# A change to a kernel

A Trainium2 kernel in raw Bass. Each change is traced through the code before it is run; then its result is given, and at the end why.

## The inputs

From the reference program:

~~~python
D_MODEL = 1024
BATCH = 1
SEQ = 512
DEPTH = 2
DEC_BATCH = 1
DEC_SEQ = 64
PAST_LEN = 512
CHUNK = 64
N_A_LAYERS = DEPTH // 2
N_B_LAYERS = DEPTH - N_A_LAYERS
M_HEADS = 8
M_DV = D_MODEL // M_HEADS
M_DK = M_DV // 2
M_IN = 2 * M_HEADS * M_DK + 2 * D_MODEL + 2 * M_HEADS
A_HEADS = 8
A_DH = D_MODEL // (2 * A_HEADS)
N_BUCKETS = 32
MAX_DISTANCE = 128
Q_BLOCK = 128
D_FF = -(-8 * D_MODEL // (3 * 256)) * 256
EPS = 1e-6
NEG_BIG = -1e30
kernel_name = 'yoco_mlstm_diffattn_stream_step'
_drawn_inputs = setup_inputs
def setup_inputs(seed: int = 0) -> dict:
    key = jax.random.key(seed)
    ks = jax.random.split(key, 40)
    def nrm(k, shape, scale):
        return jax.random.normal(k, shape, jnp.float32) * scale
    def gain(k, shape):
        return 1.0 + nrm(k, shape, 0.02)
    fan = D_MODEL ** -0.5
    b_in = nrm(ks[12], (N_A_LAYERS, M_HEADS), 0.1)
    b_f = jnp.linspace(3.0, 6.0, M_HEADS, dtype=jnp.float32)[None, :] + nrm(ks[13], (N_A_LAYERS, M_HEADS), 0.1)
    return {
        'x_prompt': nrm(ks[0], (BATCH, SEQ, D_MODEL), 1.0),
        'x_sample': nrm(ks[1], (DEC_BATCH, DEC_SEQ, D_MODEL), 1.0),
        'c_prompt': nrm(ks[2], (BATCH, D_MODEL), 1.0),
        'c_sample': nrm(ks[3], (DEC_BATCH, D_MODEL), 1.0),
        'state_mlstm_C': nrm(ks[4], (N_A_LAYERS, DEC_BATCH, M_HEADS, M_DK, M_DV), 0.1),
        'state_mlstm_n': nrm(ks[5], (N_A_LAYERS, DEC_BATCH, M_HEADS, M_DK), 0.1),
        'state_mlstm_m': jax.random.uniform(ks[6], (N_A_LAYERS, DEC_BATCH, M_HEADS), jnp.float32, 0.0, 2.0),
        'cache_k': nrm(ks[7], (DEC_BATCH, PAST_LEN, A_HEADS, 2, A_DH), 1.0),
        'cache_v': nrm(ks[8], (DEC_BATCH, PAST_LEN, A_HEADS, 2 * A_DH), 1.0),
        'ada_w': nrm(ks[9], (DEPTH, D_MODEL, 6 * D_MODEL), 0.5 * fan),
        'ada_b': nrm(ks[10], (DEPTH, 6 * D_MODEL), 0.02),
        'norm_g': gain(ks[11], (DEPTH, 2, D_MODEL)),
        'mlstm_w_in': nrm(ks[14], (N_A_LAYERS, D_MODEL, M_IN), fan),
        'mlstm_b_gates': jnp.concatenate([b_in, b_f], axis=-1),
        'mlstm_head_g': gain(ks[15], (N_A_LAYERS, M_HEADS, M_DV)),
        'mlstm_w_out': nrm(ks[16], (N_A_LAYERS, D_MODEL, D_MODEL), fan),
        'kv_norm_g': gain(ks[17], (D_MODEL,)),
        'w_k': nrm(ks[18], (D_MODEL, D_MODEL), fan),
        'w_v': nrm(ks[19], (D_MODEL, D_MODEL), fan),
        'k_norm_g': gain(ks[20], (A_DH,)),
        'attn_w_q': nrm(ks[21], (N_B_LAYERS, D_MODEL, D_MODEL), fan),
        'q_norm_g': gain(ks[22], (N_B_LAYERS, A_DH)),
        'attn_lambda': nrm(ks[23], (N_B_LAYERS, 4, A_DH), 0.1),
        'attn_head_g': gain(ks[24], (N_B_LAYERS, 2 * A_DH)),
        'attn_w_o': nrm(ks[25], (N_B_LAYERS, D_MODEL, D_MODEL), fan),
        'rel_bias': nrm(ks[26], (N_BUCKETS, A_HEADS), 0.5),
        'ffn_w_gate': nrm(ks[27], (DEPTH, D_MODEL, D_FF), fan),
        'ffn_w_up': nrm(ks[28], (DEPTH, D_MODEL, D_FF), fan),
        'ffn_w_down': nrm(ks[29], (DEPTH, D_FF, D_MODEL), D_FF ** -0.5),
    }
def setup_inputs(seed=0):
    import zlib
    import numpy as np
    out = dict(_drawn_inputs(seed))
    spreads = {}
    factors = {'mlstm_head_g': 8.0,
     'kv_norm_g': 2.85,
     'k_norm_g': 2.943,
     'q_norm_g': 8.0,
     'attn_head_g': 99.202,
     'cache_v': 35.438}
    for name, (base, spread) in spreads.items():
        noise = np.random.default_rng([zlib.crc32(name.encode()), seed]).standard_normal(out[name].shape)
        drawn = base * np.exp(spread * noise) if base else spread * noise
        out[name] = __import__('jax').numpy.asarray(drawn.astype(out[name].dtype))
    for name, factor in factors.items():
        out[name] = (out[name] * factor).astype(out[name].dtype)
    return out
~~~

## The kernel

This version passes the check below. Parts that the changes do not touch are left out, as marked.

~~~python
import math
from contextlib import ExitStack
import numpy as np
import concourse.bass as bass
from concourse import mybir
F32 = mybir.dt.float32
F32R = mybir.dt.float32r
ALU = mybir.AluOpType
ACT = mybir.ActivationFunctionType
AX = mybir.AxisListType
P = 128
D = 1024
KT = D // P
TP, TS = 512, 64
T = TP + TS
HT = T // 2
# ... lines 17 to 23 left out
FH = FT // 2
MK = FH // 2
PAST = 512
EPS = 1e-6
# ... lines 28 to 53 left out
BUF = [0, 1, 0, 1, 0, 0, 1]
SHIFT = [0, 0, 1, 0, 1, 0, 1]
N_IN, N_FFN0, N_KV, N_FFN1 = range(4)
# ... lines 57 to 59 left out
OUT_PARTS = tuple((pair, part) for part in range(2) for pair in range(4))
# ... lines 61 to 68 left out
    def wait(self, but=0):
        self.eng.wait_ge(self.sem, self.turns + (self.n - but))
def loop(eng, count, body, steps=None, per_turn=0):
# ... lines 72 to 81 left out
        steps.n, steps.turns = start + per_turn * count, 0
def build(nc, x_in, cond, consts, small, oh_line, table, w_stream, w_down, ada_w, c0n_in, kcache, vcache,
          line_dram, y_out, cp_out, cs_out, m_out, k_out, vp_out, vs_out):
    with ExitStack() as ctx:
        sem = lambda name: ctx.enter_context(nc.semaphore(name))
        psum = ctx.enter_context(nc.psum_tensor("psum", [P, 8, 512], F32))
        base = -(-nc.sbuf_base // 32) * 32
        top = [base]
        def at(name, shape, offset, dt=F32):
# ... lines 91 to 101 left out
        raw = new("raw", [P, 2, FH * P])
        w_parts = [[new(f"w_{part}{s}", [P, FH, P], F32R) for part in ("hi", "lo")] for s in range(2)]
# ... lines 104 to 111 left out
        rstd = new("rstd", [P, T])
        tmp = new("tmp", [P, 6, T])
# ... lines 114 to 123 left out
        xr = at("xr", [P, KT, T], buf_at[1])
# ... lines 125 to 127 left out
        w_q1 = [at(f"w_q1_{part}", [P, KT, P], off + n * KT * P * 4, F32R) for n, part in enumerate(("hi", "lo"))]
# ... lines 129 to 186 left out
        mean_sq = cst[:, C_MEAN:C_MEAN + 1].broadcast_to([P, P])
        LAMC, VEC = tiny[:, 0:1], tiny[:, 1:2]
        halves = lambda bank, lo=0, n=HT: psum[:, bank:bank + 2, lo:lo + n]
        as2 = lambda ap: ap.rearrange("p (a b) -> p a b", a=2)
        def head_part(part, h, c0=0, c1=T):
# ... lines 192 to 194 left out
        mod_first = sem("mod_first")
# ... lines 196 to 202 left out
        raw_in = [sem(f"raw_in{s}") for s in range(2)]
        hi_split, lo_split = sem("hi_split"), sem("lo_split")
# ... lines 205 to 207 left out
        sq_ready, acc_done, ms_ready, ms_read, y0_ready, rstd_ready = (
            sem(n) for n in ("sq_ready", "acc_done", "ms_ready", "ms_read", "y0_ready", "rstd_ready"))
# ... lines 210 to 230 left out
        lam_dot, lam_exp, xr_ready = sem("lam_dot"), sem("lam_exp"), sem("xr_ready")
# ... lines 232 to 244 left out
        def w_block(d, name):
            if name in SUM_NO:
                return w_sum4[:, :, :] if name == "S4" else w_sum[:, SUM_NO[name] - 1]
            tiles = raw[:, (d + int(name[1]) - 1) % 2, :].rearrange("p (k c) -> p k c", c=P)
# ... lines 249 to 274 left out
        hv = rstd
        rcol = tiny[:, 120:125]
        zcol, ycol, tcol = tiny[:, 125:130], tiny[:, 130:135], tiny[:, 135:140]
        mx, nmx, den, rec = (tiny[:, c:c + 6].rearrange("p (g c) -> p g c", c=2) for c in (140, 146, 152, 158))
        lam4 = tiny[:, 164:168]
        EPSC = tiny[:, 170:171]
        qgs, ahg = tiny[:, 168:169], tiny[:, 169:170]
        shift_sb = tiny[:, 172:176].rearrange("p (s g) -> p s g", g=2)
# ... lines 283 to 288 stand in the diff
        block = ctx.enter_context(nc.Block())
        def wait_evac(eng, u0, i=0):
            if u0 // 2 > 0:
                eng.wait_ge(evac[u0 % 2], i + u0 // 2)
# ... lines 293 to 295 left out
        def _(sp):
            def load_unit(u0, i=0):
                src, blocks = (w_down, FH) if is_down(u0) else (w_stream, KT)
                if u0 >= 2:
                    sp.wait_ge(lo_split, i * 2 + (u0 - 1))
                sp.dma_start(raw[:, u0 % 2, 0:blocks * P], src[i * 2 + stream_index(u0)]).then_inc(raw_in[u0 % 2], 16)
# ... lines 302 to 306 left out
            def load_quad(q, parts):
# ... lines 308 to 311 left out
                for j in parts:
                    sp.dma_start(ada_quad[:, j].rearrange("p k c -> p (k c)"), ada_w[ADA_QUADS + 4 * q + j]).then_inc(quad_in, 16)
            def load_pairs(u0, pairs, ada0=None):
                def pair(i):
                    for j in range(2):
                        load_unit(u0 + j, i)
                        if ada0 is not None:
# ... lines 319 to 321 left out
            sp.dma_start(oh_sb[:, :], oh_line).then_inc(line_in, 16)
            sp.dma_start(tab_sb[:, :], table).then_inc(line_in, 16)
            for c in range(4):
                sp.dma_start(x[:, 2 * c:2 * c + 2, :], x_in[:, 2 * c:2 * c + 2, :]).then_inc(x_in_sem[c], 16)
# ... lines 326 to 331 stand in the diff
                    sp.dma_start(line_dram[:, 0, :], line_sb[:, :]).then_inc(line_stored, 16)
                if g >= 6:
# ... lines 334 to 341 stand in the diff
            for a in range(2):
                if a == 0:
                    sp.wait_ge(c_zero, 1)
                sp.dma_start(c0n[a * DK:(a + 1) * DK, :, a, :], c0n_in[:, a::2, :]).then_inc(c0n_loaded, 16)
            for u in (3, 4):
                load_unit(u)
# ... lines 348 to 356 left out
            for h in range(H):
                load_unit(U_V + h)
# ... lines 359 to 361 left out
            def load_four(u0, q):
                for j in range(4):
                    load_unit(u0 + j)
# ... lines 365 to 381 left out
            for u in range(55, 63):
                load_unit(u)
# ... lines 384 to 389 left out
            for u in range(85, 93):
                load_unit(u)
# ... lines 392 to 408 left out
            for u in range(U_AK, U_AQ + 3):
                load_unit(u)
                if u == U_AK + 2:
                    load_head(0)
            def load_out(n):
                pair, part = OUT_PARTS[n]
                u, m, c = U_AO + n, stream_index(U_AO) + 2 * pair, 512 * part
                sp.wait_ge(lo_split, u - 1)
                sp.dma_start(raw[:, u % 2, 0:KT * P].rearrange("p (u n) -> p u n", u=2),
                             w_stream[m:m + 2, :, c:c + 512].rearrange("u p n -> p u n")).then_inc(raw_in[u % 2], 16)
# ... lines 419 to 421 left out
            for h in range(1, H):
                load_unit(U_AQ + 2 + h) if h < H - 2 else load_out(h - (H - 2))
# ... lines 424 to 433 left out
            for hf in range(2):
# ... lines 435 to 439 left out
                for n in range(1, KT // 2 + (hf == 0)):
                    sp.wait_ge(sum_ready, 16 * hf + 4 * n)
                    sp.wait_ge(ring_lo, 28 * hf + 7 * n - 5)
                    load_unit(d + 2 * n)
                    sp.wait_ge(ring_lo, 28 * hf + 7 * n - 4)
                    load_unit(d + 2 * n + 1)
# ... lines 446 to 459 stand in the diff
                pool.wait_ge(hi_split, i * 2 + (u0 + 1))
                w = n * P // pieces
                for c in range(0, n * P, w):
                    last = pool.tensor_tensor(lo[:, c:c + w], src[:, c:c + w], hi[:, c:c + w].bitcast(F32), ALU.subtract)
                last.then_inc(lo_split, 1)
            def split_pairs(u0, pairs):
                def pair(i):
                    split_unit(u0, i)
                    split_unit(u0 + 1, i)
# ... lines 469 to 471 left out
            last.then_inc(cs_zero, 1)
            for tile in c_sb:
                pool.memset(tile[:, :, :], 0.0)
# ... lines 475 to 481 stand in the diff
                split_pairs(u0, pairs)
            for h in range(-1, H):
                split_unit(U_AQ + 3 + h, pieces=4)
# ... lines 485 to 508 left out
            split_unit(120)
            split_pairs(121, 2)
            def sum_blocks(hf, n):
                d = U_FFN1 + hf * FFN_HALF + 2 * FH + 2 * n
                done, lo = 16 * hf + 4 * n, 28 * hf + 7 * n
                for j in range(2):
                    pool.wait_ge(raw_in[(d + j) % 2], 16 * ((d + j) // 2 + 1))
                separate(pool)
                for name, a, b, op, j in (("S1", "A21", "A22", ALU.add, 4), ("S2", "S1", "A11", ALU.subtract, 3),
                                          ("S3", "A11", "A21", ALU.subtract, 5), ("S4", "A12", "S2", ALU.subtract, 6)):
                    if n + hf > 0:
                        pool.wait_ge(ring_lo, lo - 7 + j + 1)
# ... lines 521 to 523 left out
                for j in range(2):
                    if n > 0:
                        product_used(pool, hf, 7 * n - (1, 5)[j])
                    src = raw[:, (d + j) % 2, 2 * MK * P:FH * P]
                    pool.tensor_scalar(w_last[j][:, 0], src, 1.0, 0.0, ALU.mult, ALU.add).then_inc(hi_split, 1)
                    pool.wait_ge(hi_split, d + j + 1)
                    pool.tensor_tensor(w_last[j][:, 1], src, w_last[j][:, 0].bitcast(F32), ALU.subtract).then_inc(lo_split, 1)
# ... lines 531 to 541 left out
        def _(pe):
            mm = pe.matmul
            def project(u0, i, parts, nk=KT, shift=0, ready=None, bank=None, k0=0, k1=None, weights=None, free=None):
# ... lines 545 to 547 left out
                if k0 == 0:
                    pe.wait_ge(lo_split, i * 2 + (u0 + 1))
# ... lines 550 to 564 left out
            def matvec(rows, w, done):
                for k in range(KT):
                    for j in range(4):
                        r = slice(32 * j, 32 * j + 32)
                        last = mm(by_unit(rows[r]), cs_col(k), w(k)[:, :, r], start=(k == 0), stop=(k == KT - 1))
                last.then_inc(done, 1)
            def modulate(p):
                for half in range(2):
                    pe.wait_ge(ada_in[half], 16 * (p + 1))
# ... lines 574 to 578 left out
            def project_values(u0, a, tails, ada0=None, between=None, free=None, banks=(range(TT), range(TT))):
                parts = act[BUF[a]]
                for nh in range(2):
                    for kp in range(4):
                        u = u0 + 4 * nh + kp
                        s = u % 2
                        pe.wait_ge(lo_split, u + 1)
                        for kk in range(2):
                            k = 2 * kp + kk
                            for tt in range(TT):
# ... lines 589 to 597 left out
                                for n, (wp, ap) in enumerate(SPLIT3):
                                    w = w_parts[s][wp][:, 4 * kk:4 * kk + 4].rearrange("p k c -> p (k c)")
                                    last = mm(psum[:, banks[nh][tt], :], parts[ap][:, k, t0:t0 + P], w,
                                              start=(k == 0 and n == 0), stop=(k == KT - 1 and n == 2))
                        last.then_inc(unit_done, 1)
                        if ada0 is not None and kp % 2 == 1:
                            modulate(ada0 + 2 * nh + kp // 2)
                        if between is not None:
                            between(4 * nh + kp)
            def norm_sums(n):
                pe.wait_ge(acc_done, 8 * n + 8)
                for half in range(2):
                    last = mm(psum[:, 6 + half, 0:HT], mean_sq,
                              tmp[:, 1, half * HT:(half + 1) * HT], start=True, stop=True)
                last.then_inc(ms_ready, 1)
            pe.wait_ge(line_in, 32)
            for half in range(2):
                n = LINE // 2
# ... lines 616 to 622 stand in the diff
                for u in range(2):
                    project(u, 0, act[0], ready=(lo_ready[A_IN], 1), k0=k, k1=k + 1 if k < KT - 1 else None)
            def first_pair(g):
# ... lines 626 to 641 stand in the diff
            for p in range(1, 4):
                project(U_Q + 2 * p, 0, act[0])
                project(U_Q + 2 * p + 1, 0, act[0])
                modulate(p)
            def columns():
# ... lines 647 to 652 left out
                mm(psum[:, 6, 80:120], one_col[0:H].broadcast_to([H, P]), ends, start=True, stop=True)
                for h in range(H):
                    o, c = DK * (h % 2), 120 + 4 * (h // 2)
                    last = mm(psum[o:o + DK, 6, c:c + 4], ident[0:H, h:h + 1].broadcast_to([H, DK]), wend, start=True, stop=True)
# ... lines 657 to 678 left out
            def core_scores(h):
# ... lines 680 to 682 left out
                for j in range(4):
                    mm(psum[:, 2, j * P:(j + 1) * P], k[:, j * P:(j + 1) * P], q[:, j * P:(j + 1) * P], start=True, stop=True)
                mm(psum[0:TS, 3, 0:TS], k[:, TP:T], q[:, TP:T], start=True, stop=True).then_inc(s_ready, 1)
# ... lines 686 to 754 left out
            def out_pair(hf, n):
# ... lines 756 to 786 left out
                pe.wait_ge(lo_split, d + 1)
                last_tile(0, 0, b1)
                pe.wait_ge(lo_split, d + 2)
# ... lines 790 to 848 left out
            def head_sums(c0, i=0):
# ... lines 850 to 853 left out
                else:
                    pe.wait_ge(rstd_ready, 3)
# ... lines 856 to 885 left out
            pe.wait_ge(ms_read, 2)
            pe.wait_ge(y0_ready, 2)
# ... lines 888 to 892 left out
            last.then_inc(ms_ready, 1)
# ... lines 894 to 917 left out
            def query_part(n, i0, i1):
                u = U_AQ + n
                if i0 == 0:
                    pe.wait_ge(lo_split, u + 1)
# ... lines 922 to 927 left out
                for i in range(i0, i1):
                    half, j = divmod(i, 3 * KT)
# ... lines 930 to 943 left out
            def query_sums_sample(n, late=False):
                if n >= 2:
                    pe.wait_ge(at_ready, 5 * n - 6 + late)
                mm(psum[:, 4, 384:448], cst[:, C_BLK:C_BLK + P], ksq[:, TP:T], start=True, stop=True).then_inc(kms_ready, 1)
# ... lines 948 to 993 left out
            def att_sums_sample(h, late=False):
                pe.wait_ge(o_out, h + 1)
                pe.wait_ge(at_ready, min(5 * H, 5 * h + 6 + late))
                mm(psum[:, 4, 448:512], mean_sq, tmp[:, 0, TP:T], start=True, stop=True).then_inc(oms_ready, 1)
            def out_part(f):
                n, c = divmod(f, 4)
                u, j, half = U_AO + n, c // 2, c % 2
                pe.wait_ge(lo_split, u + 1)
# ... lines 1002 to 1017 left out
            def out_tile(n, j, k, bank, start, last_k=False):
                u, part = U_AO + n, OUT_PARTS[n][1]
# ... lines 1020 to 1025 left out
            parts = iter(range(16))
            for g in range(5 * H + 3):
# ... lines 1028 to 1058 left out
                if g > 5 * H - 10:
                    out_part(next(parts))
            att_sums(H - 1)
            att_sums_sample(H - 1)
            for f in parts:
                out_part(f)
            pe.wait_ge(lo_split, U_AO + 5)
# ... lines 1066 to 1073 left out
            for n, banks in ((5, 4), (6, 4), (7, 0)):
                pe.wait_ge(lo_split, U_AO + n + 1)
# ... lines 1076 to 1081 left out
            ffn_last()
        @block.scalar
        def _(sa):
            steps = Steps(sa, act_step)
# ... lines 1086 to 1094 stand in the diff
                af(tmp[:, 0, :], x[:, i * 2 + m0, :], ACT.Square).then_inc(sq_ready, 1)
            def norm_guess(n):
                sa.wait_ge(ms_read, n + 1 + (n > N_KV))
                af(rstd[:, :], tmp[:, 2, :], ACT.Abs_reciprocal_sqrt).then_inc(y0_ready, 1)
            def shift_hi(a, c):
                af(act[BUF[a]][0][:, :, T:TW], mod[:, c * KT:(c + 1) * KT, :], ACT.Copy).then_inc(hi_ready[a], 1)
            def scaled_hi(a, scale, m0, i=0):
                m = i * 2 + m0
                for g, c0, c1 in grp:
                    last = af(act[BUF[a]][0][:, m, c0:c1], x[:, m, c0:c1], ACT.Copy, scale=scale(m, g))
# ... lines 1105 to 1110 left out
            for tile, k0, k1 in ((cs_tiles[0], 0, 4), (cs_tiles[1], 4, 7), (cs_tiles[2], 7, 8)):
                af(tile[:, :, 0:2], cs_in[:, k0:k1, :], ACT.Silu).then_inc(silu_ready, 1)
            sa.preload_act_table(ACT.Abs_reciprocal_sqrt)
            for m in range(KT):
# ... lines 1115 to 1121 stand in the diff
                for g, c0, c1 in grp:
                    last = af(xr[:, m, c0:c1], xr[:, m, c0:c1], ACT.Identity, scale=gain[:, 0, m, g:g + 1], bias=mod[:, m, g:g + 1])
# ... lines 1124 to 1129 stand in the diff
               bias=sml[32:32 + H, S_BG:S_BG + 1]).then_inc(evac[0], 1)
            sa.preload_act_table_set("natural_log_exp_and_others")
            sa.wait_ge(absf_ready, 1)
            steps(af(row(R_T), row(R_T), ACT.Exp, scale=-1.0))
            steps.wait()
            af(row(R_T), row(R_T), ACT.Ln, bias=one_col[0:H]).then_inc(log_ready, 1)
            for m in range(8):
                u = U_Q + m
                sa.wait_ge(unit_done, u + 1)
                af(as2(qk[:, m, :]), halves(2 * (u % 2)), ACT.Copy, scale=1.0 if m < 4 else DK ** -0.5).then_inc(evac[u % 2], 1)
# ... lines 1140 to 1142 left out
                if m == 3:
                    sa.wait_ge(rows_ready, 1)
                    steps(af(row(R_W, P), row(R_W, P), ACT.Exp))
                    af(row(R_FLOOR), row(R_MU), ACT.Exp, scale=-1.0).then_inc(floor_ready, 1)
# ... lines 1147 to 1149 left out
            def mixer_values(nh):
                sa.wait_ge(unit_done, U_V + 4 * nh + 4)
                for tt in (0, 1, 4) if nh == 0 else (4, 0, 1):
                    r = slice(0, P) if tt < 4 else slice(TS, P)
                    n = P if tt < 4 else TS
                    last = af(vm[0:n, tt, 4 * nh:4 * nh + 4, 0:P], psum[r, tt, :].rearrange("p (h e) -> p h e", h=4), ACT.Copy)
# ... lines 1156 to 1159 left out
            def decay(g):
                sa.wait_ge(dec_masked, g + 1)
                for h in range(4 * g, 4 * g + 4):
                    for j in range(TT):
                        n = P if j < 4 else TS
                        e = dec[0:n, h, j * P:j * P + n]
                        last = af(e, e, ACT.Exp, bias=acol[0:n, j, h:h + 1])
# ... lines 1167 to 1174 left out
            def core_squares(h):
                sa.wait_ge(den_read, h + 1)
                for j in range(TT):
                    n = P if j < 4 else TS
                    b, c = (6, 129 * j) if j < 3 else (7, 129 * (j - 3))
                    last = af(hn[j], psum[0:n, b, c:c + P], ACT.Square, accum_out=ssq[0:n, j:j + 1])
                last.then_inc(ssq_ready, 1)
            def core_guess(h):
                sa.wait_ge(z_ready, h + 1)
                af(y5, z5, ACT.Abs_reciprocal_sqrt).then_inc(fy_ready, 1)
# ... lines 1185 to 1189 left out
            def gated_hi(h):
                sa.wait_ge(vn_ready, h + 1)
                af(act[1][0][:, h, 0:T], hv[:, :], ACT.Copy).then_inc(hi_ready[A_HN], 1)
            for h in range(H + 1):
# ... lines 1194 to 1204 left out
                if h < H:
                    u = U_O + h
                    sa.wait_ge(unit_done, u + 1)
                    af(as2(sg[:, h % 2, :]), halves(0), ACT.Sigmoid).then_inc(evac[u % 2], 1)
# ... lines 1209 to 1231 left out
            def hidden(c0, u0):
                def tile(i, first=False):
# ... lines 1234 to 1241 left out
                    af(hid[0][:, i, :], tmp[:, 5, :], ACT.Copy).then_inc(hhi_ready, 1)
                tile(0, first=c0 == 0)
                loop(sa, FH - 1, lambda i: tile(i + 1))
            def ring_part(hf, g):
# ... lines 1246 to 1249 left out
                else:
                    u = d + int(name[1]) - 1
                    sa.wait_ge(raw_in[u % 2], 16 * (u // 2 + 1))
                ring_free(sa, hf, g)
                af(w_ring[:, (g + 2) % 4, 0], w_block(d, name), ACT.Copy).then_inc(ring_hi, 1)
            def hidden_mixed(hf):
                c0, u0 = FH * (2 + hf), U_FFN1 + hf * FFN_HALF
                def tile(i, odd, between=(), first=False):
# ... lines 1258 to 1269 left out
                    af(hid[0][:, i, :], tmp[:, 5 if odd else 1, :], ACT.Copy).then_inc(hhi_ready, 1)
                def two_tiles(i, between=()):
                    tile(i * 2 + 1, True)
                    for m, row_ in enumerate((0, 1)):
                        sa.wait_ge(mix_sum, i * 3 + (3 * MK * hf + 1 + 2 * m))
                        af(mix_hi[:, 2 * m:2 * m + 2, i, :], as2(tmp[:, row_, :]), ACT.Copy).then_inc(mix_hi_ready, 1)
# ... lines 1276 to 1280 left out
                for g in range(7 * (KT // 2)):
                    n, j = divmod(g, 7)
                    if j == 0:
# ... lines 1284 to 1288 left out
                        af(tmp[:, 0, 0:HT], psum[:, (4, 7)[n % 2], 0:HT], ACT.Copy).then_inc(first_kept, 1)
# ... lines 1290 to 1301 left out
            def kq_square(c, u):
# ... lines 1303 to 1311 left out
                af(ksq[:, :], kq, ACT.Square).then_inc(ksq_ready, 1)
            def kq_guess(c):
                sa.wait_ge(kz_ready, c + 1)
                af(tmp[:, 3, :], tmp[:, 2, :], ACT.Abs_reciprocal_sqrt).then_inc(ky_ready, 1)
            norm_guess(N_KV)
            sa.wait_ge(ms_read, N_KV + 2)
            af(ycol, zcol, ACT.Abs_reciprocal_sqrt).then_inc(y0_ready, 1)
# ... lines 1319 to 1335 left out
            def query_z(n):
# ... lines 1337 to 1339 left out
                af(zq[:, 0:TP], psum[:, 6, :], ACT.Identity, bias=EPSC).then_inc(kz_ready, 1)
            def query_guess(n):
# ... lines 1342 to 1344 left out
                af(yq[:, :], yq[:, :], ACT.Exp, scale=-0.5).then_inc(ky_ready, 1)
# ... lines 1346 to 1371 left out
            def out_prompt(h):
                af(tmp[:, 5, 0:TP], psum[:, 5, :], ACT.Copy).then_inc(o_out, 1)
# ... lines 1374 to 1376 left out
                af(tmp[:, 0, :], tmp[:, 5, :], ACT.Square).then_inc(osq_ready, 1)
# ... lines 1378 to 1382 left out
            def z_prompt(h):
                af(tmp[:, 1, 0:TP], psum[:, 6, :], ACT.Identity, bias=EPSC, scale=D / P).then_inc(oz_ready, 1)
            def head_guess(h):
# ... lines 1386 to 1388 left out
                af(tmp[:, 2, :], tmp[:, 2, :], ACT.Exp, scale=-0.5).then_inc(oy_ready, 1)
            def head_hi(h):
# ... lines 1391 to 1397 left out
                af(head_part(0, h), o_place[h][:, :], ACT.Copy, scale=ahg).then_inc(hi_ready[A_O], 1)
# ... lines 1399 to 1455 left out
        def _(ve):
# ... lines 1457 to 1459 left out
            tt_, ts_, stt = ve.tensor_tensor, ve.tensor_scalar, ve.scalar_tensor_tensor
            def set_gain(n, c):
                return stt(out=gain[:, n], in0=mod[:, 8 * c:8 * c + 8, :], scalar=1.0,
                           in1=sml[:, S_NG + 16 * n:S_NG + 16 * n + 16].rearrange("p (m g) -> p m g", g=2),
                           op0=ALU.add, op1=ALU.mult)
            def modulation(n0, n1, done, norm=None):
                p, units = (n0 - ADA_START) // 2, n1 - n0
                cols = rstd[:, 0:32 * units]
# ... lines 1468 to 1485 left out
            def newton(y, z, t, out):
                steps(tt_(t, y, y, ALU.mult))
                steps.wait()
                steps(stt(out=t, in0=t, scalar=-0.5, in1=z, op0=ALU.mult, op1=ALU.mult))
                steps.wait()
                return stt(out=out, in0=t, scalar=1.5, in1=y, op0=ALU.add, op1=ALU.mult)
            def norm_rstd(n):
                ve.wait_ge(ms_ready, n + 1 + (n > N_KV))
                ts_(as2(tmp[:, 2, :]), halves(6), EPS, None, ALU.add).then_inc(ms_read, 1)
                ve.wait_ge(ms_read, n + 1 + (n > N_KV))
                ve.wait_ge(y0_ready, n + 1 + (n > N_KV))
                newton(rstd[:, :], tmp[:, 2, :], tmp[:, 3, :], rstd[:, :]).then_inc(rstd_ready, 1)
                ve.wait_ge(rstd_ready, n + 1)
            def acc_clear(sums=0):
                if sums:
                    ve.wait_ge(ms_ready, sums)
                steps(ve.memset(tmp[:, 1, :], 0.0))
                steps.wait()
            def acc_tile(n, m0, i=0):
# ... lines 1505 to 1512 stand in the diff
                    ALU.subtract).then_inc(lo_ready[a], 1)
            def scaled_lo(a, scale, m0, i=0):
                m = i * 2 + m0
                ve.wait_ge(hi_ready[a], i * 2 + (m0 + 1 + SHIFT[a]))
                for g, c0, c1 in grp:
                    last = stt(out=act[BUF[a]][1][:, m, c0:c1], in0=x[:, m, c0:c1], scalar=scale(m, g),
                               in1=act[BUF[a]][0][:, m, c0:c1].bitcast(F32), op0=ALU.mult, op1=ALU.subtract)
# ... lines 1520 to 1523 left out
            def residual(u0, c, norm=None, feeds=()):
                def pair(i):
                    for j in range(2):
                        s, m = (u0 + j) % 2, i * 2 + j
                        ve.wait_ge(unit_done, i * 2 + (u0 + j + 1))
                        for half, a0, a1, g in parts3:
                            xs = x[:, m, half * HT + a0:half * HT + a1]
                            last = stt(out=xs, in0=psum[:, 2 * s + half, a0:a1], scalar=mod[:, i * 2 + (8 * c + j), g:g + 1],
# ... lines 1532 to 1535 left out
                        for a, scale in feeds:
                            scaled_lo(a, scale, j, i)
                        if norm is not None:
                            acc_tile(norm, j, i)
                loop(ve, KT // 2, pair)
            def hidden(c0, u0, q0=None):
                def tile(i, first=False):
# ... lines 1543 to 1546 left out
                    tt_(as2(tmp[:, 2, :]), halves(2), as2(rstd[:, :]), ALU.mult).then_inc(evac[1], 1)
# ... lines 1548 to 1551 left out
                    tt_(as2(tmp[:, 3, :]), halves(0), as2(rstd[:, :]), ALU.mult).then_inc(evac[0], 1)
                    ve.wait_ge(evac[0], i + ((u0 + 1) // 2 + 1))
                    ve.wait_ge(sg_ready, i + (c0 + 1))
                    for g, a0, a1 in grp:
                        last = stt(out=tmp[:, 5, a0:a1], in0=tmp[:, 3, a0:a1], scalar=shift_sb[:, 1, g:g + 1],
# ... lines 1557 to 1560 left out
                    tt_(hid[1][:, i, :], tmp[:, 5, :], hid[0][:, i, :].bitcast(F32), ALU.subtract).then_inc(hid_ready, 1)
# ... lines 1562 to 1566 left out
                if q0 is None:
                    loop(ve, FH - 1, lambda i: tile(i + 1))
                else:
                    if q0 > 0:
                        modulation_four(q0 - 1)
                    loop(ve, (FH - 1) // 2, two_tiles)
# ... lines 1573 to 1586 stand in the diff
                steps(ve.transpose(first_cols[m % 2], first_rows(m)))
                steps.wait()
                steps(tt_(mod[:, m:m + KT + 1:KT, :], by_unit(first_cols[m % 2])[:, :, 0:2],
                          sml[:, S_ADAB:S_ADAB + 4 * KT].rearrange("p (a m g) -> p a m g", a=2, g=2)[:, :, m, :], ALU.add))
                steps.wait()
                stt(out=gain[:, 0, m, :], in0=mod[:, KT + m, :], scalar=1.0, in1=sml[:, S_NG + 2 * m:S_NG + 2 * m + 2],
                    op0=ALU.add, op1=ALU.mult).then_inc(mod_first, 1)
            def first_lo(m):
# ... lines 1595 to 1605 stand in the diff
            steps.wait()
            ve.reduce_sum(lam4[:, 0:2], tmp[:, 4, 0:128].rearrange("p (a d) -> p a d", a=2), AX.X).then_inc(lam_dot, 1)
            steps(ve.memset(vm[TS:P, 4], 0.0))
# ... lines 1609 to 1611 left out
            stt(out=row(R_T), in0=row(R_F), scalar=-1.0, in1=row(R_F), op0=ALU.mult, op1=ALU.max).then_inc(absf_ready, 1)
            ve.wait_ge(log_ready, 1)
            steps(stt(out=row(R_F), in0=row(R_F), scalar=0.0, in1=row(R_T), op0=ALU.min, op1=ALU.subtract))
# ... lines 1615 to 1619 left out
            steps(tt_(row(R_A), row(R_IG), row(R_B), ALU.subtract))
            steps.wait()
            for c0, c1, m0 in ((0, TP, 0.0), (TP, T, sml[0:H, S_M0:S_M0 + 1])):
                steps(ve.tensor_tensor_scan(row(R_MU, c0, c1), row(R_A, c0, c1), row(R_A, c0, c1), m0, ALU.max, ALU.max))
# ... lines 1624 to 1626 left out
            for j in range(1, 4):
                steps(ts_(row(R_W, j * P, (j + 1) * P), row(R_NEG, j * P, (j + 1) * P), row(R_NEG, j * P - 1, j * P), None, ALU.subtract))
# ... lines 1629 to 1637 left out
            steps(stt(out=LAMC, in0=lam4[:, 3:4], scalar=-LAM_INIT, in1=lam4[:, 2:3], op0=ALU.add, op1=ALU.subtract))
# ... lines 1639 to 1744 left out
            def gated_lo(h):
                ve.wait_ge(vn_ready, h + 1)
                ve.wait_ge(hi_ready[A_HN], h + 1)
                tt_(act[1][1][:, h, 0:T], hv[:, :], act[1][0][:, h, 0:T].bitcast(F32), ALU.subtract).then_inc(lo_ready[A_HN], 1)
# ... lines 1749 to 1780 left out
            def kq_raw(c, u):
# ... lines 1782 to 1787 left out
                tt_(as2(kf[:, c % 2, :]), halves(2 * s), as2(rstd[:, :]), ALU.mult).then_inc(evac[s], 1)
            def kq_mean(c):
# ... lines 1790 to 1794 left out
                ts_(as2(tmp[:, 2, :]), halves(6), EPS, None, ALU.add).then_inc(kz_ready, 1)
# ... lines 1796 to 1802 left out
            def kq_scale(c, root):
                steps.wait()
                dst, g = (kt_sb[c][:, :], sml[:, S_KG:S_KG + 1]) if c < H else (q_sb[:, (c - H) % 2, :], qgs)
                stt(out=dst, in0=kf[:, c % 2, :], scalar=g, in1=root, op0=ALU.mult, op1=ALU.mult).then_inc(k_ready, 1)
# ... lines 1807 to 1830 left out
            ve.wait_ge(ms_ready, N_KV + 2)
            ts_(zcol, psum[:, 4, 0:TT], EPS, None, ALU.add).then_inc(ms_read, 1)
            ve.wait_ge(ms_read, N_KV + 2)
            ve.wait_ge(y0_ready, N_KV + 2)
# ... lines 1835 to 1852 left out
            def query_first(n):
# ... lines 1854 to 1856 left out
                tt_(kf[:, n % 2, 0:HT], psum[:, 7, 0:HT], rstd[:, 0:HT], ALU.mult).then_inc(q_half_read, 1)
            def query_second(n):
# ... lines 1859 to 1861 left out
                tt_(kf[:, n % 2, HT:T], psum[:, 7, 0:HT], rstd[:, HT:T], ALU.mult).then_inc(evac[u % 2], 1)
# ... lines 1863 to 1889 left out
            def head_lo(h):
                ve.wait_ge(hi_ready[A_O], h + 1)
                stt(out=head_part(1, h), in0=o_place[h][:, :], scalar=ahg, in1=head_part(0, h).bitcast(F32),
                    op0=ALU.mult, op1=ALU.subtract).then_inc(lo_ready[A_O], 1)
            def part_to_x(f):
                n, c = divmod(f, 4)
                m, half = 2 * OUT_PARTS[n][0] + c // 2, c % 2
# ... lines 1897 to 1964 left out
            def ring_rest(hf, g):
# ... lines 1966 to 1968 left out
                tt_(w[:, 1], w_block(d, PRODUCTS[j]), w[:, 0].bitcast(F32), ALU.subtract).then_inc(ring_lo, 1)
            def hidden_mixed(hf):
                c0, u0 = FH * (2 + hf), U_FFN1 + hf * FFN_HALF
                even, odd = as2(tmp[:, 1, :]), as2(tmp[:, 5, :])
                def tile(i, is_odd, gate_parts=(), up_parts=(), sums=None, first=False):
# ... lines 1974 to 1977 left out
                    tt_(as2(tmp[:, 2, :]), halves(bank), as2(rstd[:, :]), ALU.mult).then_inc(first_gate if first else evac[1], 1)
# ... lines 1979 to 1983 left out
                    tt_(as2(tmp[:, 3, :]), halves(0), as2(rstd[:, :]), ALU.mult).then_inc(evac[0], 1)
# ... lines 1985 to 1996 left out
                    tt_(hid[1][:, i, :], h, hid[0][:, i, :].bitcast(F32), ALU.subtract).then_inc(hid_ready, 1)
                def two_tiles(i, gate_parts=(), up_parts=()):
                    done = lambda n: i * 2 + (2 * MK * hf + n)
                    summed = lambda n: i * 3 + (3 * MK * hf + n)
                    def first_sums():
                        mix = as2(tmp[:, 0, :])
                        tt_(mix[:, 0], even[:, 1], even[:, 0], ALU.subtract)
                        tt_(mix[:, 1], odd[:, 1], even[:, 1], ALU.subtract).then_inc(mix_sum, 1)
                    tile(i * 2 + 1, True, sums=first_sums)
                    ve.wait_ge(mix_sum, summed(1))
                    tt_(even[:, 1], as2(tmp[:, 0, :])[:, 1], even[:, 0], ALU.add).then_inc(mix_sum, 1)
                    ve.wait_ge(mix_sum, summed(2))
                    tt_(even[:, 0], odd[:, 0], even[:, 1], ALU.subtract).then_inc(mix_sum, 1)
                    ve.wait_ge(mix_hi_ready, done(1))
                    tt_(mix_lo[:, 0:2, i, :], as2(tmp[:, 0, :]), mix_hi[:, 0:2, i, :].bitcast(F32), ALU.subtract).then_inc(mix_lo_ready, 1)
                    ve.wait_ge(mix_hi_ready, done(2))
                    tt_(hid_both[:, :, i * 2, HT:T], even, mix_hi[:, 2:4, i, :].bitcast(F32), ALU.subtract).then_inc(mix_lo_ready, 1)
# ... lines 2014 to 2169 left out
~~~

## The check

Each version is built for the chip and then run in the instruction-level simulator with its race detector on. The run must end, and the outputs must be finite and agree with the reference within bounds. A version can fail by a data race, a semaphore race, a deadlock, NaN or inf, wrong values, a read of memory that it has not written, or a refusal by the build. The simulator fills memory that was never written with NaN and refuses most reads of bytes that still belong to an earlier tile.

## Change 1, to the kernel above

~~~diff
--- before.py
+++ after.py
@@ -283,6 +283,7 @@
         first_rows = lambda g: psum[:, 4 + g % 4, 0:64]
         pair_rows = lambda p, n=1: psum[:, 5, 64 * (p % 8):64 * (p % 8) + 64 * n]
         quad_rows = psum[:, 4, 0:4 * 32]
+        first_ms, first_norm = (psum[:, b:b + 2, 128:128 + HT] for b in (6, 4))
         first_cols = [tmp[:, 5, 64 * c:64 * c + 64] for c in (1, 2)]
         quad_cols = tmp[:, 0, 0:4 * 32]
         by_unit = lambda ap: ap.rearrange("p (u c) -> p u c", c=32)
@@ -326,6 +327,8 @@
             for c0, c1 in ((C_ID, C_MEAN + 1), (C_BLK, C_HEAD), (C_OHC, NCONST)):
                 sp.dma_start(cst[:, c0:c1], consts[:, c0:c1]).then_inc(params_ready, 16)
             sp.dma_start(sml[:, :], small).then_inc(params_ready, 16)
+            for u in range(2):
+                load_unit(u)
             for g in range(KT):
                 if g == 6:
                     sp.wait_ge(line_done, 2)
@@ -334,8 +337,6 @@
                     sp.wait_ge(first_mv, g - 5)
                 sp.dma_start(ada_first[:, g % 6].rearrange("p u k c -> p u (k c)"),
                              ada_w[g:g + KT + 1:KT].rearrange("u p n -> p u n")).then_inc(ada_first_in[g], 16)
-                if g < 2:
-                    load_unit(g)
             load_unit(2)
             load_ada(16)
             load_ada(17)
@@ -446,14 +447,14 @@
         @block.gpsimd
         def _(pool):
             steps = Steps(pool, pool_step)
-            def split_unit(u0, i=0, parts=None, used=None, pieces=1):
+            def split_unit(u0, i=0, used=None, pieces=1):
                 s, n = u0 % 2, (FH if is_down(u0) else KT)
                 src = raw[:, s, 0:n * P]
-                hi, lo = ((parts or w_parts[s])[part][:, 0:n].rearrange("p k c -> p (k c)") for part in range(2))
+                hi, lo = (w_parts[s][part][:, 0:n].rearrange("p k c -> p (k c)") for part in range(2))
                 pool.wait_ge(raw_in[s], i * 16 + 16 * (u0 // 2 + 1))
                 if used:
                     used()
-                elif u0 >= 2 and parts is None:
+                elif u0 >= 2:
                     pool.wait_ge(unit_done, i * 2 + (u0 - 1))
                 separate(pool)
                 pool.tensor_scalar(hi, src, 1.0, 0.0, ALU.mult, ALU.add).then_inc(hi_split, 1)
@@ -475,7 +476,7 @@
             pool.memset(c0n[:, :, :, :], 0.0).then_inc(c_zero, 1)
             split_unit(0)
             split_unit(1)
-            split_unit(2, parts=w_q1)
+            pool.wait_ge(lo_split, 3)
             split_pairs(3, 26)
             pool.wait_ge(state_stored, 128)
             for u0, pairs in ((55, 4), (63, 11), (85, 4), (93, 9)):
@@ -616,7 +617,13 @@
                 mm(psum[0:H, 2 + half, 0:n], tab_sb[:, :], oh_sb[:, half * n:(half + 1) * n],
                    start=True, stop=True).then_inc(line_mm, 1)
             pe.wait_ge(params_ready, 64)
-            norm_sums(N_IN)
+            pe.wait_ge(sq_ready, KT)
+            for half in range(2):
+                mm(first_ms[:, half], mean_sq, tmp[:, 3, half * HT:(half + 1) * HT], start=True, stop=False)
+            pe.wait_ge(acc_done, KT)
+            for half in range(2):
+                last = mm(first_ms[:, half], mean_sq, tmp[:, 1, half * HT:(half + 1) * HT], start=False, stop=True)
+            last.then_inc(ms_ready, 1)
             def first_step(k):
                 if k == 0:
                     pe.wait_ge(line_done, 2)
@@ -626,16 +633,14 @@
                 pe.wait_ge(ada_first_in[g], 16)
                 if g >= 4:
                     pe.wait_ge(mod_first, g - 3)
-                elif g == 2:
-                    pe.wait_ge(ms_read, 1)
                 matvec(first_rows(g), lambda k: ada_first[:, g % 6, :, k, :], first_mv)
             pe.wait_ge(silu_ready, 3)
-            for g in range(4):
+            for g in range(3):
                 first_pair(g)
             for g in range(KT):
                 first_step(g)
-                if g < 4:
-                    first_pair(g + 4)
+                if g + 3 < KT:
+                    first_pair(g + 3)
             pe.wait_ge(mod_first, KT)
             project(U_Q + 1, 0, act[0], weights=w_q1)
             modulate(0)
@@ -1086,9 +1091,9 @@
             af = sa.activation
             grp = ((0, 0, TP), (1, TP, T))
             def first_square(m):
-                if m >= 3:
-                    sa.wait_ge(acc_done, m - 2)
-                af(tmp[:, (0, 3, 4)[m % 3], :], x[:, m, :], ACT.Square).then_inc(sq_ready, 1)
+                if m >= 4:
+                    sa.wait_ge(acc_done, m - 3)
+                af(tmp[:, (0, 3, 4)[m % 3] if m else 1, :], x[:, m, :], ACT.Square).then_inc(sq_ready, 1)
             def square_tile(n, m0, i=0):
                 sa.wait_ge(acc_done, i * 2 + (8 * n + m0))
                 separate(sa)
@@ -1115,7 +1120,8 @@
                 if m % 2 == 0:
                     sa.wait_ge(x_in_sem[m // 2], 16)
                 first_square(m)
-            norm_guess(N_IN)
+            sa.wait_ge(ms_ready, 1)
+            af(first_norm, first_ms, ACT.Abs_reciprocal_sqrt, bias=EPSC).then_inc(y0_ready, 1)
             for m in range(KT):
                 sa.wait_ge(xr_ready, m + 1)
                 sa.wait_ge(mod_first, m + 1)
@@ -1124,6 +1130,8 @@
                 last.then_inc(xm_ready, 1)
                 sa.wait_ge(xm_ready, m + 1)
                 af(act[0][0][:, m, 0:T], xr[:, m, :], ACT.Copy).then_inc(hi_ready[A_IN], 1)
+            sa.wait_ge(raw_in[0], 32)
+            af(w_q1[0][:, :, :].rearrange("p k c -> p (k c)"), raw[:, 0, 0:KT * P], ACT.Copy).then_inc(hi_split, 1)
             sa.wait_ge(unit_done, 1)
             af(as2(row(R_IG)), psum[0:H, 0:2, 0:HT], ACT.Identity, bias=sml[0:H, S_BG:S_BG + 1])
             af(as2(row(R_F)), psum[32:32 + H, 0:2, 0:HT], ACT.Identity,
@@ -1505,8 +1513,7 @@
                 ve.wait_ge(sq_ready, i * 2 + (8 * n + m0 + 1))
                 if 8 * n + m0 > 0:
                     ve.wait_ge(acc_done, i * 2 + (8 * n + m0))
-                sq = tmp[:, (0, 3, 4)[m0 % 3] if n == N_IN else 0, :]
-                tt_(tmp[:, 1, :], tmp[:, 1, :], sq, ALU.add).then_inc(acc_done, 1)
+                tt_(tmp[:, 1, :], tmp[:, 1, :], tmp[:, 0, :], ALU.add).then_inc(acc_done, 1)
             def shift_lo(a, c):
                 ve.wait_ge(hi_ready[a], 1)
                 tt_(act[BUF[a]][1][:, :, T:TW], mod[:, 8 * c:8 * c + 8, :], act[BUF[a]][0][:, :, T:TW].bitcast(F32),
@@ -1573,14 +1580,22 @@
             steps(ve.memset(tiny[:, :], 0.0))
             steps.wait()
             steps(ve.memset(EPSC, EPS))
-            acc_clear()
             for half in range(2):
                 ve.wait_ge(line_mm, half + 1)
                 n = LINE // 2
                 ve.tensor_copy(line_sb[:, half * n:(half + 1) * n], psum[0:H, 2 + half, 0:n]).then_inc(line_done, 1)
-            for m in range(KT):
-                acc_tile(N_IN, m)
-            norm_rstd(N_IN)
+            for m in range(1, KT - 1):
+                ve.wait_ge(sq_ready, m + 1)
+                if m > 1:
+                    ve.wait_ge(acc_done, m - 1)
+                tt_(tmp[:, 1, :], tmp[:, 1, :], tmp[:, (0, 3, 4)[m % 3], :], ALU.add).then_inc(acc_done, 1 if m < KT - 2 else 3)
+            ve.wait_ge(y0_ready, 1)
+            steps(stt(out=as2(tmp[:, 2, :]), in0=first_norm, scalar=-0.5, in1=first_norm, op0=ALU.mult, op1=ALU.mult))
+            steps.wait()
+            stt(out=as2(tmp[:, 2, :]), in0=first_ms, scalar=EPS, in1=as2(tmp[:, 2, :]), op0=ALU.add, op1=ALU.mult).then_inc(ms_read, 1)
+            ve.wait_ge(ms_read, 1)
+            stt(out=first_norm, in0=as2(tmp[:, 2, :]), scalar=1.5, in1=first_norm, op0=ALU.add, op1=ALU.mult).then_inc(rstd_ready, 1)
+            ve.wait_ge(rstd_ready, 1)
             ve.wait_ge(params_ready, 64)
             def first_modulation(m):
                 ve.wait_ge(first_mv, m + 1)
@@ -1595,11 +1610,14 @@
                 ve.wait_ge(hi_ready[A_IN], m + 1)
                 tt_(act[0][1][:, m, 0:T], xr[:, m, :], act[0][0][:, m, 0:T].bitcast(F32), ALU.subtract).then_inc(lo_ready[A_IN], 1)
             for m in range(KT):
-                tt_(xr[:, m, :], x[:, m, :], rstd[:, :], ALU.mult).then_inc(xr_ready, 1)
+                tt_(as2(xr[:, m, :]), as2(x[:, m, :]), first_norm, ALU.mult).then_inc(xr_ready, 1)
                 first_modulation(m)
                 if m >= 1:
                     first_lo(m - 1)
             first_lo(KT - 1)
+            ve.wait_ge(hi_split, 3)
+            tt_(*(t.rearrange("p k c -> p (k c)") for t in (w_q1[1][:, :, :], raw[:, 0:1, 0:KT * P], w_q1[0][:, :, :].bitcast(F32))),
+                ALU.subtract).then_inc(lo_split, 1)
             lp = sml[:, S_LAM:S_LAM + 256].rearrange("p (a d) -> p a d", a=4)
             for n in range(2):
                 steps(tt_(tmp[:, 4, 64 * n:64 * n + 64], lp[:, 2 * n], lp[:, 2 * n + 1], ALU.mult))
~~~

### Trace

1. Hunks in order.
- `first_ms` is banks 6 and 7, columns 128:416; `first_norm` is banks 4 and 5, columns 128:416.
- SP loads units 0 and 1 before the `ada_first` loads.
- `split_unit` loses `parts`. Pool's split of unit 2 becomes `pool.wait_ge(lo_split, 3)`.
- PE's first norm sum becomes two accumulating matmuls per bank, over `tmp[:, 3]` and then `tmp[:, 1]`.
- `first_pair` loses its `ms_read` wait, and its lead drops from four to three.
- ACT puts square 0 in `tmp[:, 1]`, writes the root guess to PSUM, and writes the hi part of `w_q1`.
- `acc_tile` always reads `tmp[:, 0]`.
- DVE drops `acc_clear`, adds squares 1 to 6, does Newton on PSUM operands, multiplies x by `first_norm`, and writes the lo part of `w_q1`.

2. Squares: which slots and which counts? ACT fills rows 1, 3, 4, 0, 3, 4, 0, 3 for m=0..7. DVE adds m=1..6. The add for m=1 waits `sq_ready` 2, so row 1 holds square 0. ACT m=4 waits `acc_done` 1, the add that read row 3; m=7 waits 4, the add of m=4. The adds give 1,2,3,4,5, and the last gives 3 more, for 8. PE reads row 3 (square 7) after `sq_ready` 8 and row 1 after `acc_done` 8. Every square is counted once, and later `8 * n` counts keep their base.

3. Accumulation: does `start=True` in bank 7 clear bank 6? The zero region is one bank, so it does not. Both second matmuls have `start=False` and accumulate. A later matvec in bank 6 clears written bits but not the completed sums in columns 128:416. The values survive.

4. EPSC: the removed `acc_clear` carried a `steps.wait()`. Does ACT still see EPS? The memset precedes the adds in DVE's FIFO, and ACT waits `ms_ready` 1, which follows `acc_done` 8. The Trainium skill calls the VectorE queue strict FIFO, and the adds come behind the memset. The address is clear of the other operands.

5. Newton values: `-0.5*y*y`, then `(ms+EPS)` times that, then `(t+1.5)*y`. The formula is right. Waits on `steps`, `ms_read` and `rstd_ready` separate the dependent operations. All four norm semaphores gain 1, as before.

6. Operand legality: `in0=first_norm ... in1=first_norm` gives one VectorE instruction two PSUM tensors. The Trainium skill's PSUM page allows at most one and states that the second is read as zeros on the chip, without an error. Modelled so, t becomes 0 and the result is 1.5*y, a finite wrong norm. Whether the builder refuses this form is not stated. This is a real fault by the hardware rule; its visible form is uncertain. The other two Newton operations have one PSUM input each.

7. Unit 2: can ACT's `hi_split` increment satisfy Pool's wait of 2 for unit 1? ACT reaches the copy after `mod_first` 8. That needs `first_pair(3)`, issued after `first_step(0)`, whose project of unit 1 waits `lo_split` 2. Both Pool splits are finished by then. ACT makes `hi_split` 3, DVE waits 3 and makes `lo_split` 3, and Pool and PE proceed. The increments are ordered.

8. Does reloading raw overtake DVE? `load_unit(2)` waits `lo_split` 1, and ACT waits `raw_in[0]` 32. `load_unit(4)` waits `lo_split` 3, after both new readers. `raw[:, 0:1, 0:KT*P]` flattens to [128,1024], matching w_q1. The neighbours of the w_q1 alias are left out, so nothing is concluded there.

9. Deadlock with lead three? Pairs 0,1,2 run first. Step 0 needs lo 0, which comes after modulation 1; pair 1 exists. Step 1 needs modulation 2, hence pair 2. Step 2 needs modulation 3, hence pair 3, issued after step 0. Pair 4 waits `mod_first` 1. Step 7 follows pair 7, issued after step 4. No cycle. Early unit loads cannot block either, since u0<2 has no wait.

10. What orders the PSUM banks? PE finishes the first_ms group with `ms_ready`, waits `silu_ready` 3, and for g=0 only `ada_first_in[0]` 16. Its matvec writes `first_rows(0)`, bank 4 columns 0:64. ACT, freed by the same `ms_ready`, writes `first_norm` in banks 4 and 5. No wait on `y0_ready` precedes the PE write. Pair 1 does the same in bank 5. Pair 2 writes bank 6 while ACT and DVE read first_ms there; the removed `elif g == 2` wait had ordered that bank.

11. Does byte separation close it? Columns 0:64 and 128:416 never overlap, so it is not a byte race. The Trainium skill states that two engines in the same bank and quadrant at once collide even in disjoint columns, reads included. matvec covers all four quadrants and both norm tiles cover 128 partitions.

12. A middle trip: DVE m=0 ends modulation with `mod_first` 1. Then m=1 reads `first_norm` in banks 4 and 5, while PE pair 4 needs only `mod_first` 1 and its input, and writes bank 4. For m=2, pair 5 writes bank 5 beside the multiply after `mod_first` 2. At m=7 the multiply precedes `mod_first` 8, so `modulate(0)` into bank 5 is ordered after every norm read. The middle trips stay open.

13. Ranking: the unordered shared banks come first, at pairs 0 to 2 and again in the m loop. The double PSUM input in step 6 is second, and could surface as wrong values or a refusal. If the detector judges only bytes and the simulator reads both inputs, the version would pass, since counts, values and handoffs are sound. The forecast is a PSUM bank conflict between PE's matvec and the ACT or DVE use of the norm tiles.

Verdict before the run: it fails with a data race (chance of passing: 40 in 100).

### Result

The version was refused by the build.

~~~text
AssertionError: scalar_tensor_tensor: in0 and in1 cannot both be in PSUM; an instruction reads at most one non-scalar input from PSUM (copy one to SBUF first)
  line 2177, in kernel: build(nc, *ins, line, *outs)
  line 1463, in build: @block.vector
  line 1593, in _: steps(stt(out=as2(tmp[:, 2, :]), in0=first_norm, scalar=-0.5, in1=first_norm, op0=ALU.mult, op1=ALU.mult))
~~~

## Trying a fix

Step 6 found this fault: line 1593 is the `scalar_tensor_tensor` whose `in0` and `in1` are both `first_norm` in PSUM. One factor must come from SBUF; `tmp[:, 2, :]`, already the Newton scratch row, can hold it. The other printed Newton operations need no change.

~~~diff
--- before.py
+++ after.py
@@ -1591,5 +1591,7 @@
                 tt_(tmp[:, 1, :], tmp[:, 1, :], tmp[:, (0, 3, 4)[m % 3], :], ALU.add).then_inc(acc_done, 1 if m < KT - 2 else 3)
             ve.wait_ge(y0_ready, 1)
-            steps(stt(out=as2(tmp[:, 2, :]), in0=first_norm, scalar=-0.5, in1=first_norm, op0=ALU.mult, op1=ALU.mult))
+            steps(ve.tensor_copy(as2(tmp[:, 2, :]), first_norm))
+            steps.wait()
+            steps(stt(out=as2(tmp[:, 2, :]), in0=as2(tmp[:, 2, :]), scalar=-0.5, in1=first_norm, op0=ALU.mult, op1=ALU.mult))
             steps.wait()
             stt(out=as2(tmp[:, 2, :]), in0=first_ms, scalar=EPS, in1=as2(tmp[:, 2, :]), op0=ALU.add, op1=ALU.mult).then_inc(ms_read, 1)
~~~

The copy and the product each read one PSUM tensor, and `steps.wait()` orders the copy before the product. The in-place product keeps `-0.5*y*y`, and no shared count moves because `steps` counts its own additions. The remaining risk is what the refusal hid: the disjoint columns of banks 4 to 7 used by PE beside ACT and DVE, or the left-out neighbours of `w_q1`. A pass is more likely than not. Chance of passing: 77 in 100.

The patched version failed with a data race.

~~~text
PsumBankConflict: PSUM bank conflict (core 0): PE WRITE(psum) and the earlier Activation WRITE(psum) both use PSUM bank 4, partitions 0-31, and nothing orders them: the earlier instruction is Activation instruction #12 and engine PE is only synchronized with Activation instructions through #11. Two engines may not access one 2048-byte PSUM bank within the same 32-partition quadrant at the same time, reads included and whether or not their bytes overlap (here partitions 0-127 on Activation and 0-31 on PE): the bank is one single-ported RAM per partition and the hardware does not arbitrate. On trn2 the NEFF runs to completion and NRT reports TRAINIUM_NC_ERROR_TYPE_PSUM_COLLISION (NRT_EXEC_COMPLETED_WITH_ERR, code 1004), a colliding read can return corrupted data and a colliding Activation or DVE write is mostly dropped; measured for every pairing of a PE write, an Activation read or write and a DVE read or write in one block, clean across quadrants and across banks. Order the two with a semaphore wait, or put them on different banks. (neuron-cc's scheduler fences such pairs, in a pass 
~~~

### A second try, on top of the first

The first fault is gone: the build accepts the Newton operands, and the bank conflict of steps 10 to 12, which the refusal hid, now shows. ACT's guess writes `first_norm` in PSUM bank 4, and `first_pair(0)` writes `first_rows(0)` there, partitions 0-31 first. PE knows Activation only through #11, not #12. DVE keeps reading `first_norm` in banks 4 and 5 through the m loop while pairs 4 and 5 write them. Projections use banks 0 to 3 and `first_rows` rotates over 4 to 7, so no PSUM bank is free: the norm has to live in SBUF, and `rstd` held it before the change. `first_ms` in bank 6 has the same slip at pair 2, since the change removed the `ms_read` wait. With the norm in SBUF the added copy is needless.

~~~diff
--- before.py
+++ after.py
@@ -284,5 +284,5 @@
         pair_rows = lambda p, n=1: psum[:, 5, 64 * (p % 8):64 * (p % 8) + 64 * n]
         quad_rows = psum[:, 4, 0:4 * 32]
-        first_ms, first_norm = (psum[:, b:b + 2, 128:128 + HT] for b in (6, 4))
+        first_ms, first_norm = psum[:, 6:8, 128:128 + HT], as2(rstd[:, :])
         first_cols = [tmp[:, 5, 64 * c:64 * c + 64] for c in (1, 2)]
         quad_cols = tmp[:, 0, 0:4 * 32]
@@ -634,4 +634,6 @@
                 if g >= 4:
                     pe.wait_ge(mod_first, g - 3)
+                elif g == 2:
+                    pe.wait_ge(ms_read, 1)
                 matvec(first_rows(g), lambda k: ada_first[:, g % 6, :, k, :], first_mv)
             pe.wait_ge(silu_ready, 3)
@@ -1591,7 +1593,5 @@
                 tt_(tmp[:, 1, :], tmp[:, 1, :], tmp[:, (0, 3, 4)[m % 3], :], ALU.add).then_inc(acc_done, 1 if m < KT - 2 else 3)
             ve.wait_ge(y0_ready, 1)
-            steps(ve.tensor_copy(as2(tmp[:, 2, :]), first_norm))
-            steps.wait()
-            steps(stt(out=as2(tmp[:, 2, :]), in0=as2(tmp[:, 2, :]), scalar=-0.5, in1=first_norm, op0=ALU.mult, op1=ALU.mult))
+            steps(stt(out=as2(tmp[:, 2, :]), in0=first_norm, scalar=-0.5, in1=first_norm, op0=ALU.mult, op1=ALU.mult))
             steps.wait()
             stt(out=as2(tmp[:, 2, :]), in0=first_ms, scalar=EPS, in1=as2(tmp[:, 2, :]), op0=ALU.add, op1=ALU.mult).then_inc(ms_read, 1)
~~~

Banks 4 and 5 then hold only `first_rows` in this stretch, and pairs from 4 on wait `mod_first` for the bank they reuse. Pair 2 waits `ms_read` 1, which follows both the ACT and the DVE read of `first_ms`, so pairs 2 and 3 are ordered. That wait needs only the norm sums issued earlier, so no cycle arises. `rstd` is free until then, as before the change. What remains is the relocated `w_q1` split and its left-out neighbours. Chance of passing: 84 in 100.

The patched version passed the check.

The run confirms the three edits together: Newton's y in `rstd`, pair 2's restored wait, and no copy; the patched version was not run on a chip. The patch cures both faults. It gives up the PSUM-resident norm and the early start of pair 2. "The norm has to live in SBUF" is too strong: confining the rotation of `first_rows` to banks 6 and 7, with matching waits, would leave 4 and 5 to the norm. The sentence that projections use banks 0 to 3 rests on the printed evacuations, since the body of `project` is partly left out.

## Why change 1 failed

The builder's rule decides the first fault: a VectorE instruction takes at most one tensor input from PSUM, and a value multiplied by itself counts as two inputs. The message gives it, and the Trainium skill's PSUM page states the same limit. Before the change, `newton` squared `rstd` in SBUF.

The second fault showed once the build went through. Two engines that use one bank in the same quadrant need a wait between them, whatever the columns and even if both only read. Before the change the root and the final norm were in no bank. The sums lay in banks 6 and 7, which pairs 0 and 1 do not write, and pair 2 waited for `ms_read` 1. The change put the norm in two banks of the matvec rotation and dropped that wait. In the patched version only the sums are in PSUM, and the restored wait orders them.

On a chip. The build refuses this version, so no program exists and nothing reaches a chip.

The trace in hindsight. Step 6 found the exact line and the limit, but left the outcome open with "Whether the builder refuses this form is not stated". Step 13 then ranked the bank conflict first. For the result of this version that order was wrong: the operands are fixed in the printed `stt` call, so the fault is present on every schedule, and an operand check meets it before any instruction runs. That a builder would make this check was not printed, but the fault's certainty was.

The bank conflict of steps 10 and 11 was real as well. The first try's run reported it as soon as the operands were legal, so step 13's case of a detector that "judges only bytes" does not arise.

Step 12's examples are false. PE issues pair 4 after `first_step(1)`, which by step 9 needs modulation 2, so DVE's multiplies for m = 1 and m = 2 are already behind it; pair 5 likewise follows the multiply for m = 3. Later multiplies were open, such as m = 3 beside pair 4, so its conclusion that the middle trips stay open holds.

Step 4's closing by strict FIFO alone was loose; the semaphore chain through `acc_done` 8 and `ms_ready` comes from later VectorE instructions.

To carry over. When a change moves an intermediate from SBUF to PSUM, list every VectorE instruction that reads it and count its PSUM tensor inputs, a value multiplied by itself counting as two. Then list every other engine's use of its banks until the last read, and find the wait that orders each. A fixed operand violation that the build checks should rank above a bank conflict, since that check meets it before any instruction runs, but both need mending.
